# Two adaptively modulated transformer blocks with FFNs and mixed attention layers

A Trainium2 kernel in raw Bass, and a series of changes to it. Each change is traced through the code, then its result is given.

The kernel runs six stages, four FFNs and two mixing layers `mix1` and `mix2`, over 512 tokens of width 1024 held in SBUF. The sync engine streams weight slabs into `raw`, the Scalar engine copies each to `wh`, GpSimd forms the remainder `wl`, and the PE multiplies with both parts into two accumulator banks. The Scalar and Vector engines evacuate the banks, apply activations, softmax and norms, and build the modulation from pieces that are loaded into `adaw`, most of them during the FFN loops. Counting semaphores order the engines, and `Chain` makes an engine wait for its own earlier instructions. Buffers of the FFN and of the mixing layers share SBUF from the offset `shared` upward.

## The inputs

The reference program's inputs, by name, type and shape:

~~~text
x: float32 [1, 512, 1024]
c: float32 [1, 1024]
w_ada: float32 [1, 1024, 9216]
b_ada: float32 [1, 9216]
g_pre: float32 [1, 3, 1024]
g_post: float32 [1, 3, 1024]
w_gu1: float32 [1, 1024, 5632]
w_dn1: float32 [1, 2816, 1024]
w_gu2: float32 [1, 1024, 5632]
w_dn2: float32 [1, 2816, 1024]
w_in: float32 [1, 1024, 8224]
w_a2: float32 [1, 16, 512]
b_a: float32 [1, 512]
b_f: float32 [1, 16]
g_gla: float32 [1, 1024]
w_pa: float32 [1, 1024, 1024]
w_pb: float32 [1, 1024, 1024]
w_out: float32 [1, 1024, 1024]
c_2: float32 [1, 1024]
ada_w_2: float32 [1, 1024, 9216]
ada_b_2: float32 [1, 9216]
norm1_w_2: float32 [1, 1024]
ffn1_w_in_2: float32 [1, 1024, 5632]
ffn1_w_out_2: float32 [1, 2816, 1024]
norm2_w_2: float32 [1, 1024]
w_in_2: float32 [1, 1024, 5400]
cmp_k_pe_2: float32 [1, 32, 64]
cmp_k_w1_2: float32 [1, 2048, 128]
cmp_k_w2_2: float32 [1, 128, 64]
cmp_v_pe_2: float32 [1, 32, 64]
cmp_v_w1_2: float32 [1, 2048, 128]
cmp_v_w2_2: float32 [1, 128, 64]
ret_norm_w_2: float32 [1, 512]
w_nsa_up_2: float32 [1, 512, 1024]
w_ret_up_2: float32 [1, 512, 1024]
w_out_2: float32 [1, 1024, 1024]
norm3_w_2: float32 [1, 1024]
ffn2_w_in_2: float32 [1, 1024, 5632]
ffn2_w_out_2: float32 [1, 2816, 1024]
final_norm_w_2: float32 [1024]
~~~

## The kernel

This version passes the check below. Parts that the changes do not touch are left out, as marked.

~~~python
from contextlib import ExitStack
import numpy as np
import concourse.bass as bass
from concourse import mybir
ALU = mybir.AluOpType
ACT = mybir.ActivationFunctionType
AX = mybir.AxisListType
F32 = mybir.dt.float32
F32R = mybir.dt.float32r
BF16 = mybir.dt.bfloat16
I8 = mybir.dt.int8
P = 128
D = 1024
T = 512
DF = 2816
KT = D // P
FT = DF // P
TT = T // P
EPS = 1e-6
NEG = -1e30
HG = 4
FP = 8
NP = 4
NC = T // 16 - 1
LEVELS = (128, 64, 32, 16, 8, 4, 2)
COLS = {}
# ... lines 27 to 32 left out
NCOLS = _cols([("c1", 8), ("c2", 8), ("b_ada1", 72), ("b_ada2", 72), ("g_pre", 24), ("g_post", 24),
               ("norm1", 8), ("norm2", 8), ("norm3", 8), ("final", 8), ("b_a", 4), ("g_gla", 8),
               ("b_f", 1), ("ret_norm", 4)])
FFN_SLABS = 2 * FT + 3 * KT
NSA_LINKS = 28
RET_LINKS = 4
# ... lines 39 to 52 left out
STAGES = [("ffn", 0), ("mix1", 0), ("ffn", 1), ("ffn", 2), ("mix2", 0), ("ffn", 3)]
class Chain:
    def __init__(self, engine, sem):
        self.engine, self.sem, self.base, self.k, self.per, self.i = engine, sem, 0, 0, 0, 0
    def link(self, instruction):
        instruction.then_inc(self.sem, 1)
        self.k += 1
        self.engine.wait_ge(self.sem, self.base + self.k + self.per * self.i)
    def enter(self, i, per):
        self.base, self.k, self.per, self.i = self.base + self.k, 0, per, i
    def leave(self, runs):
        assert self.k == self.per, f"{self.k} links in the body, {self.per} said"
        self.base, self.k, self.per, self.i = self.base + self.per * runs, 0, 0, 0
def build(nc, A, stages=STAGES, last=True):
    phases, n_slabs = plan(stages)
    AP = bass.AP
    ds = bass.ds
    with ExitStack() as ctx:
        def sem(name):
            return ctx.enter_context(nc.semaphore(name))
        cursor = [nc.sbuf_base + (-nc.sbuf_base) % 64]
        def sb(name, shape, dt=F32):
            size = int(np.prod(shape[1:])) * {BF16: 2}.get(dt, 4)
            t = nc.alloc_sbuf_tensor_at(name, shape, dt, offset=cursor[0])
            cursor[0] += size + (-size) % 64
            assert cursor[0] <= nc.sbuf_usable_end, (name, cursor[0] - nc.sbuf_usable_end)
            return t
# ... lines 80 to 86 left out
        cursor[0] = h_end
        raw = sb("raw", [P, 2, KT, P])
        wh = [sb(f"w_hi{s}", [P, KT, P], F32R) for s in range(2)]
        wl = [sb(f"w_lo{s}", [P, KT, P], F32R) for s in range(2)]
        ssacc = sb("ssacc", [P, T])
        sq = sb("sq", [P, 2, T])
        rstd = sb("rstd", [P, T])
        ones = sb("ones", [P, P])
        ident = sb("ident", [P, P])
        cols = sb("cols", [P, NCOLS])
        silu_c = sb("silu_c", [P, 2, KT])
        mod = sb("mod", [P, 2, 72])
        pre_a = sb("pre_a", [P, KT])
        post_g = sb("post_g", [P, KT])
        epsc = sb("epsc", [P, 1])
        tick = sb("tick", [1, 8])
        wa2 = sb("wa2", [16, 4 * P])
        shared = cursor[0]
        act_h = sb("act_hi", [P, FT, T], F32R)
        act_l = sb("act_lo", [P, FT, T], F32R)
        sg = sb("sg", [P, T])
        prod = sb("prod", [P, T])
        adaw = sb("adaw", [P, 2, KT, 256])
        adac = sb("adac", [P, 2, 256])
        nu = sb("norm_u", [P, 2, T])
        nv = sb("norm_v", [P, 2, T])
        cursor[0] = shared
        oah = sb("oa_hi", [P, KT, T], F32R)
        oal = sb("oa_lo", [P, KT, T], F32R)
        fneg16 = sb("fneg16", [48, T])
        ob_at = cursor[0]
# ... lines 118 to 228 left out
        bank = [ctx.enter_context(nc.psum_tensor(f"bank{b}", [P, T], F32)) for b in range(8)]
        acc = bank[0:2]
        ST, SC0, SC1, SC2, TP, OV = bank[2:8]
        SC = [SC0, SC1]
        TB = [TP, ST]
# ... lines 234 to 269 left out
        hx, hz = hh[:], hl[:]
        def lin(c, n=0, i=0):
            return c + n * i if n else c
        def group_of(kind, n):
            return {("x", 0): 0, ("ffn", 0): 1, ("mix1", 0): 3, ("ffn", 1): 5, ("ffn", 2): 7,
                    ("mix2", 0): 8, ("ffn", 3): 9}[kind, n]
        def tile_evacuated(eng, m, n=0, i=0):
            eng.wait_ge(acc_free[m % 2], lin(m // 2 + 1, n // 2, i))
        block = ctx.enter_context(nc.Block())
        @block.sync
        def _(sp):
            W = A["slabs"]
            for c in range(2):
                sp.dma_start(raw[:, c], W[c]).then_inc(raw_in[c], 16)
            with sp.Fori(1, n_slabs // 2) as i:
                for s in range(2):
                    sp.wait_ge(lo_done, 2 * i + s - 1)
                    sp.dma_start(raw[:, s], W[ds(2 * i + s, 1)].rearrange("a p k n -> p (a k) n"))\
                      .then_inc(raw_in[s], 16)
            if n_slabs % 2:
                sp.wait_ge(lo_done, n_slabs - 2)
                sp.dma_start(raw[:, 0], W[n_slabs - 1]).then_inc(raw_in[0], 16)
        @block.gpsimd
        def _(pool):
            def low(s, c):
                pool.wait_ge(hi_done, c + 1)
                nc.gpsimd.tensor_tensor(wl[s][:], raw[:, s], wh[s][:], ALU.subtract).then_inc(lo_done, 1)
            with pool.Fori(0, n_slabs // 2) as i:
                for s in range(2):
                    low(s, 2 * i + s)
            if n_slabs % 2:
                low(0, n_slabs - 1)
        @block.scalar
        def _(act):
            chain = Chain(act, act_chain)
            def high(c, n=0, i=0):
                if c >= n_slabs and not n:
                    return
                act.wait_ge(raw_in[c % 2], lin(16 * (c // 2 + 1), 8 * n, i))
                if c >= 2:
                    act.wait_ge(slab_done, lin(c - 1, n, i))
                nc.scalar.activation(wh[c % 2][:], raw[:, c % 2], ACT.Copy).then_inc(hi_done, 1)
            def ada_load(g, n=0, i=0):
                if g >= 2:
                    act.wait_ge(ada_acc, lin(g - 1, n, i))
                piece = A["ada"][g] if not n else A["ada"][ds(lin(g, n, i), 1)].rearrange("a p k n -> p (a k) n")
                act.dma_start(adaw[:, g % 2], piece).then_inc(ada_in[g % 2], 16)
            def square(src, k, j, n=0, i=0):
                if 9 * k + j:
                    act.wait_ge(ssadd, lin(9 * k + j, n, i))
                nc.scalar.activation(sq[:, j % 2], src, ACT.Square).then_inc(sq_done, 1)
            def std(k):
                act.wait_ge(ss_sum, k + 1)
                nc.scalar.activation(rstd[:], ST[:], ACT.Sqrt, scale=1.0 / D, bias=epsc[:, 0:1]).then_inc(std_done, 1)
            def split_h(p, sh):
                for n in range(KT):
                    act.wait_ge(u_done, 8 * p + n + 1)
                    nc.scalar.activation(hh[:, n], nu[:, n % 2], ACT.Identity, scale=pre_a[:, n:n + 1],
                                         bias=sh[:, n:n + 1]).then_inc(hh_done, 1)
            def residual(block1, k):
                if block1:
                    std(k)
                    for n in range(KT):
                        act.wait_ge(x_done, 8 * [1, 3, 5].index(k) + n + 1)
                        square(x[:, n], k + 1, n)
            def out_tiles(c, m, per, block1, k):
                def pair(i, n):
                    for u in range(2):
                        for s in range(per):
                            cc = c + u * per + s
                            act.wait_ge(slab_done, lin(cc + 1, n, i))
                            high(cc + 2, n, i)
                        t = m + u
                        if block1:
                            square(acc[t % 2][:], k, u, 2 if n else 0, i)
                            j = ds(2 * i + u, 1) if n else ds(u, 1)
                            act_y = y[:, j].rearrange("p a t -> p (a t)")
                            nc.scalar.activation(act_y, acc[t % 2][:], ACT.Copy).then_inc(acc_free[t % 2], 1)
                        else:
                            tile_evacuated(act, t, 2 if n else 0, i)
                            j = ds(2 * i + u, 1)
                            square(x[:, j].rearrange("p a t -> p (a t)"), k, u, 2 if n else 0, i)
                end = c + KT * per == n_slabs
                with act.Fori(0, KT // 2 - (1 if end else 0)) as i:
                    pair(i, 2 * per)
                if end:
                    i = KT // 2 - 1
                    for u in range(2):
                        for s in range(per):
                            cc = c + 2 * per * i + u * per + s
                            act.wait_ge(slab_done, cc + 1)
                            high(cc + 2)
                        t = m + 2 * i + u
                        j = 2 * i + u
                        if block1:
                            square(acc[t % 2][:], k, j)
                            nc.scalar.activation(y[:, j], acc[t % 2][:], ACT.Copy).then_inc(acc_free[t % 2], 1)
                        else:
                            tile_evacuated(act, t)
                            square(x[:, j], k, j)
            def ffn(c, m, f):
                def unit(i, ada):
                    act.wait_ge(slab_done, lin(c + 1, 2, i))
                    high(c + 2, 2, i)
                    act.wait_ge(acc_free[(m + 1) % 2], (m + 1) // 2 + i)
                    nc.scalar.activation(sg[:], acc[m % 2][:], ACT.Silu).then_inc(acc_free[m % 2], 1)
                    act.wait_ge(slab_done, lin(c + 2, 2, i))
                    high(c + 3, 2, i)
                    tile_evacuated(act, m + 1, 2, i)
                    nc.scalar.activation(act_h[:, ds(i, 1)].rearrange("p a t -> p (a t)"), prod[:], ACT.Copy)\
                        .then_inc(prodhi, 1)
                    if ada is not None:
                        ada_load(ada + 2, 2, i)
                        ada_load(ada + 3, 2, i)
# ... lines 384 to 387 left out
                for first, runs, ada, load in ADA_RUNS[f]:
                    with act.Fori(first, first + runs) as i:
                        unit(i, ada if load else None)
                k = group_of("ffn", f)
                out_tiles(c + 2 * FT, m + 2 * FT, 3, f < 2, k)
                residual(f < 2, k)
            def step(c, n=0, i=0):
                act.wait_ge(slab_done, lin(c + 1, n, i))
                high(c + 2, n, i)
            def leave(dst, m, func=ACT.Copy, **kw):
                nc.scalar.activation(dst, acc[m % 2][:], func, **kw).then_inc(acc_free[m % 2], 1)
            def mix1(c, m, _):
                act.wait_ge(slab_done, c)
                act.wait_ge(h_done, 16)
                for dst, name in ((lmask, "lmask"), (segm, "segm")):
                    act.dma_start(dst[:], A[name]).then_inc(m1_in, 16)
                step(c)
                nc.scalar.activation(nar[:], acc[m % 2][0:48, :], ACT.Copy).then_inc(acc_free[m % 2], 1)
                tile_evacuated(act, m)
                chain.link(nc.scalar.activation(nar2[32:48, :], nar[32:48, :], ACT.Identity,
                                                bias=cols[32:48, COLS["b_f"]:COLS["b_f"] + 1]))
                chain.link(nc.scalar.activation(nar[32:48, :], nar2[32:48, :], ACT.Abs))
                chain.link(nc.scalar.activation(nar[32:48, :], nar[32:48, :], ACT.Exp, scale=-1.0))
                nc.scalar.activation(nar[32:48, :], nar[32:48, :], ACT.Ln, bias=1.0).then_inc(la_l, 1)
                for h in range(HG):
                    act.wait_ge(la_ready, h + 1)
                    b = COLS["b_a"] + h
                    nc.scalar.activation(lev[:, h], (SC0, SC1, SC2, TP)[h][:], ACT.Identity, bias=cols[:, b:b + 1]).then_inc(la_x, 1)
                act.wait_ge(la_x, HG)
                chain.link(nc.scalar.activation(lt4[:], lev[:, 0:HG], ACT.Abs))
                chain.link(nc.scalar.activation(lt4[:], lt4[:], ACT.Exp, scale=-1.0))
                nc.scalar.activation(lt4[:], lt4[:], ACT.Ln, bias=1.0).then_inc(la_l, 1)
                act.wait_ge(la_done, 1)
                act.dma_start(A["fneg_dram"], fneg16[32:48, :]).then_inc(f_stored, 16)
                c, m = c + 1, m + 1
                with act.Fori(0, HG) as i:
                    gla_head(c, m, i)
                c, m = c + 6 * HG, m + 6 * HG
                act.wait_ge(f_stored, 16)
                act.wait_ge(g_lo, 2 * HG)
                act.dma_start(identb[:], A["identb"]).then_inc(m1_in, 16)
                act.dma_start(trib[:], A["trib"]).then_inc(m1_in, 16)
                with act.Fori(0, FP) as i:
                    fox_pair(c, m, i)
                c, m = c + 4 * FP, m + 4 * FP
                act.wait_ge(f_lo, FP)
                with act.Fori(0, KT) as i:
                    step(c, 2, i)
                    act.wait_ge(acc_free[(m + 1) % 2], (m + 1) // 2 + i)
                    leave(sga1[:], m, ACT.Sigmoid)
                    step(c + 1, 2, i)
                c, m = c + 2 * KT, m + 2 * KT
                with act.Fori(0, KT // 2) as i:
                    for u in range(2):
                        step(c + u, 2, i)
                        act.wait_ge(p_sum, 2 * i + u + 1)
                        nc.scalar.activation(oah[:, ds(2 * i + u, 1)].rearrange("p a t -> p (a t)"), mt[:, u], ACT.Copy)\
                            .then_inc(p_hi, 1)
                c, m = c + KT, m + KT
                k = group_of("mix1", 0)
                out_tiles(c, m, 1, True, k)
                residual(True, k)
# ... lines 450 to 640 left out
        def _(dve):
            V = nc.vector
            chain = Chain(dve, dve_chain)
            def ada_sum(g, b, n=0, i=0):
                s = g % 2
                dve.wait_ge(ada_in[s], lin(16 * (g // 2 + 1), 8 * n, i))
                if g >= 2:
                    dve.wait_ge(ada_cols, lin(g - 1, n, i))
                chain.link(V.tensor_scalar(adac[:, s], adaw[:, s, 0], silu_c[:, b, 0:1], None, ALU.mult))
                for k in range(1, KT):
                    ins = V.scalar_tensor_tensor(adac[:, s], adaw[:, s, k], silu_c[:, b, k:k + 1], adac[:, s],
# ... lines 652 to 655 left out
            def ada_add(g, b, n=0, i=0):
                dve.wait_ge(ada_cols, lin(g + 1, n, i))
                at = 2 * (g - 36 * b)
                j = ds(lin(at, 2 * n, i), 2)
                jb = ds(lin(COLS["b_ada1"] + 72 * b + at, 2 * n, i), 2)
                V.tensor_tensor(mod[:, b, j], (TP if g % 2 == 0 else OV)[:, 0:2], cols[:, jb], ALU.add).then_inc(ada_mod, 1)
            def add_squares(k, j, n=0, i=0):
                dve.wait_ge(sq_done, lin(8 * k + j + 1, n, i))
                dve.wait_ge(ssadd, lin(9 * k + j + 1, n, i))
                V.tensor_tensor(ssacc[:], ssacc[:], sq[:, j % 2], ALU.add).then_inc(ssadd, 1)
            def clear_squares(k):
# ... lines 667 to 669 left out
            def reciprocal_std(k):
                dve.wait_ge(std_done, k + 1)
                chain.link(V.reciprocal(rstd[:], rstd[:]))
# ... lines 673 to 677 left out
                def u(n):
                    V.tensor_tensor(nu[:, n % 2], x[:, n], rstd[:], ALU.mult).then_inc(u_done, 1)
# ... lines 680 to 688 left out
            def set_post(b, v, half, gain):
                gate = mod[:, b, 24 * v + 16:24 * v + 24]
                if gain is not None:
                    chain.link(V.scalar_tensor_tensor(post_g[:], gate, half, cols[:, gain:gain + KT], ALU.mult, ALU.mult))
                else:
                    chain.link(V.tensor_scalar(post_g[:], gate, half, None, ALU.mult))
            def out_tiles(c, m, per, block1, k):
                clear_squares(k)
                with dve.Fori(0, KT // 2) as i:
                    for u in range(2):
                        t = m + u
                        if not block1:
                            dve.wait_ge(slab_done, lin(c + (u + 1) * per, 2 * per, i))
                            j = ds(2 * i + u, 1)
                            xj = x[:, j].rearrange("p a t -> p (a t)")
                            V.scalar_tensor_tensor(xj, acc[t % 2][:], post_g[:, j], xj, ALU.mult, ALU.add)\
                                .then_inc(acc_free[t % 2], 1)
                        add_squares(k, u, 2, i)
            def residual(block1, k):
                if not block1:
                    return
                reciprocal_std(k)
                clear_squares(k + 1)
                base = 8 * [1, 3, 5].index(k)
                for n in range(KT):
                    chain.link(V.scalar_tensor_tensor(nu[:, n % 2], y[:, n], post_g[:, n:n + 1], rstd[:], ALU.mult, ALU.mult))
                    V.tensor_tensor(x[:, n], x[:, n], nu[:, n % 2], ALU.add).then_inc(x_done, 1)
                    if n:
                        add_squares(k + 1, n - 1)
                add_squares(k + 1, KT - 1)
            def ffn(c, m, f):
                def unit(i, ada, b):
                    if ada is not None:
                        ada_sum(ada, b, 2, i)
                        ada_sum(ada + 1, b, 2, i)
                    dve.wait_ge(slab_done, lin(c + 2, 2, i))
                    tile_evacuated(dve, m, 2, i)
                    dve.wait_ge(prodhi, FT * f + i)
                    dve.wait_ge(prodlo, FT * f + i)
                    V.tensor_tensor(prod[:], acc[(m + 1) % 2][:], sg[:], ALU.mult)\
                        .then_inc(acc_free[(m + 1) % 2], 1)
                    if ada is not None:
                        ada_add(ada, b, 2, i)
                        ada_add(ada + 1, b, 2, i)
                    tile_evacuated(dve, m + 1, 2, i)
                    dve.wait_ge(prodhi, FT * f + i + 1)
                    j = ds(i, 1)
                    V.tensor_tensor(act_l[:, j].rearrange("p a t -> p (a t)"), prod[:],
                                    act_h[:, j].rearrange("p a t -> p (a t)"), ALU.subtract).then_inc(prodlo, 1)
                for first, runs, ada, load in ADA_RUNS[f]:
                    with dve.Fori(first, first + runs) as i:
                        b = 0 if ada is not None and ada < 36 else 1
                        chain.enter(i - first, 14 if ada is not None else 0)
                        unit(i, ada, b)
                    chain.leave(runs)
                b, v = ((0, 0), (0, 2), (1, 0), (1, 2))[f]
                set_post(b, v, 0.5, COLS["g_post"] + 8 * v if b == 0 else None)
                k = group_of("ffn", f)
                out_tiles(c + 2 * FT, m + 2 * FT, 3, f < 2, k)
                residual(f < 2, k)
            def holds_waits(n):
                V.memset(tick[:, n % 8:n % 8 + 1], 0.0)
            def mix1(c, m, _):
                dve.wait_ge(m1_in, 32)
                dve.wait_ge(la_l, 1)
                chain.link(V.scalar_tensor_tensor(nar2[32:48, :], nar2[32:48, :], 0.0, nar[32:48, :], ALU.min, ALU.subtract))
                chain.link(V.memset(fneg16[32:48, :], 1.0))
                chain.link(V.tensor_tensor_scan(nar[32:48, :], fneg16[32:48, :], nar2[32:48, :], 0.0, ALU.mult, ALU.subtract))
                V.tensor_copy(fneg16[32:48, :], nar[32:48, :]).then_inc(la_done, 1)
                dve.wait_ge(la_l, 2)
                chain.link(V.scalar_tensor_tensor(lt4[:], lev[:, 0:HG], 0.0, lt4[:], ALU.min, ALU.subtract))
                chain.link(V.tensor_scalar(lt4[:], lt4[:], 1.0 / 16.0, None, ALU.mult))
                for h in range(HG):
                    ins = V.tensor_tensor_scan(lac[:, h], segm[:], lt4[:, h], 0.0, ALU.mult, ALU.add)
                chain.link(ins)
                c, m = c + 1, m + 1
                with dve.Fori(0, HG) as i:
                    chain.enter(i, 4)
                    gla_head(c, m, i)
                chain.leave(HG)
                c, m = c + 6 * HG, m + 6 * HG
                with dve.Fori(0, FP) as i:
                    chain.enter(i, 8)
                    fox_pair(c, m, i)
                chain.leave(FP)
                c, m = c + 4 * FP, m + 4 * FP
                set_post(0, 1, 1.0, COLS["g_post"] + 8)
                with dve.Fori(0, KT) as i:
                    dve.wait_ge(slab_done, c + 2 + 2 * i)
                    tile_evacuated(dve, m, 2, i)
                    V.tensor_tensor(mg[:, ds(i, 1)].rearrange("p a t -> p (a t)"), acc[(m + 1) % 2][:], sga1[:], ALU.mult)\
                        .then_inc(acc_free[(m + 1) % 2], 1)
                c, m = c + 2 * KT, m + 2 * KT
                with dve.Fori(0, KT // 2) as i:
                    for u in range(2):
                        j = ds(2 * i + u, 1)
                        flat = lambda b: b[:, j].rearrange("p a t -> p (a t)")
                        dve.wait_ge(slab_done, c + u + 1 + 2 * i)
                        dve.wait_ge(p_lo, 2 * i + u)
                        V.tensor_tensor(mt[:, u], acc[(m + u) % 2][:], flat(sgb), ALU.mult).then_inc(acc_free[(m + u) % 2], 1)
                        tile_evacuated(dve, m + u, 2, i)
                        V.tensor_tensor(mt[:, u], mt[:, u], flat(mg), ALU.add).then_inc(p_sum, 1)
                        dve.wait_ge(p_sum, 2 * i + u + 1)
                        dve.wait_ge(p_hi, 2 * i + u + 1)
                        V.tensor_tensor(flat(oal), mt[:, u], flat(oah), ALU.subtract).then_inc(p_lo, 1)
                c, m = c + KT, m + KT
                k = group_of("mix1", 0)
                out_tiles(c, m, 1, True, k)
                residual(True, k)
            def gla_head(c, m, i):
# ... lines 799 to 816 left out
                    V.tensor_tensor(lv[:, :, b // 2:], lv[:, :, b // 2:], qv[:, :, b // 2:], ALU.mult)
                    ins = V.tensor_tensor(lv[:, :, :b // 2], lv[:, :, :b // 2], kv[:, :, :b // 2], ALU.mult)
                ins.then_inc(g_lev_ready, 1)
                dve.wait_ge(g_cross_exp, i + 1)
                V.tensor_tensor(qp[:], gq[:], eq[:], ALU.mult)
                chain.link(V.tensor_tensor(kp[:], gk[:], ek[:], ALU.mult))
                V.tensor_scalar(k0[:], kp[:, 0:P], eq[:, 2 * P - 1:2 * P], None, ALU.mult)
                V.tensor_copy(qc[:, 0:P], qp[:, 2 * P:3 * P])
                V.tensor_scalar(qc[:, P:2 * P], qp[:, 3 * P:4 * P], eq[:, 3 * P - 1:3 * P], None, ALU.mult).then_inc(g_cross_ready, 1)
                for e in range(2):
                    dve.wait_ge(g_vT, 2 * i + e + 1)
                    V.tensor_copy(vtok[:, :, P * e:P * (e + 1)], (TP, OV)[e][:].rearrange("p (k q) -> p k q", q=P)).then_inc(g_vtok, 1)
                for l in range(len(LEVELS) + 1):
                    dve.wait_ge(g_scores, 8 * i + l + 1)
                    dve.wait_ge(g_picked, 8 * i + l)
                    holds_waits(l)
                    V.copy_predicated(adiag[:], lmask[:, l:l + 1].to_broadcast([P, TT, P]),
                                      SC[l % 2][:].rearrange("p (k q) -> p k q", q=P)).then_inc(g_picked, 1)
                dve.wait_ge(g_osq, 2 * i + 2)
                dve.wait_ge(g_osum, i)
                V.tensor_tensor(osum[:], osq[:, 0], osq[:, 1], ALU.add).then_inc(g_osum, 1)
                dve.wait_ge(g_std, i + 1)
                chain.link(V.reciprocal(rstd[:], rstd[:]))
                dve.wait_ge(g_lo, 2 * i)
                for e in range(2):
                    ins = V.scalar_tensor_tensor(og[:, e], (OV, TP)[e][:], gsel[:, e:e + 1], rstd[:], ALU.mult, ALU.mult)
                    ins.then_inc(g_read, 1)
                dve.wait_ge(g_read, 2 * i + 2)
                tile_evacuated(dve, m + 4, 6, i)
                tile_evacuated(dve, m + 5, 6, i)
                for e in range(2):
                    V.tensor_tensor(og[:, e], og[:, e], sr[:, e], ALU.mult).then_inc(g_gated, 1)
                dve.wait_ge(g_gated, 2 * i + 2)
                for e in range(2):
                    dve.wait_ge(g_hi, 2 * i + e + 1)
                    j = ds(2 * i + e, 1)
                    V.tensor_tensor(oal[:, j].rearrange("p a t -> p (a t)"), og[:, e],
                                    oah[:, j].rearrange("p a t -> p (a t)"), ALU.subtract).then_inc(g_lo, 1)
            def fox_pair(c, m, i):
                dve.wait_ge(f_vT, i + 1)
                V.tensor_copy(fvtok[:], SC2[:].rearrange("p (k q) -> p k q", q=P)).then_inc(f_vtok, 1)
                dve.wait_ge(fneg_in, 16 * i + 16)
                for n in range(8 + 1):
                    if n < 8:
                        w = P * (n % 4 + 1)
                        dve.wait_ge(f_s, 8 * i + n + 1)
                        if n >= 4:
                            dve.wait_ge(f_t, 8 * i + n - 3)
                        holds_waits(n)
                        V.tensor_tensor_reduce(out=pb[:, n % 4, 0:w], in0=SC[n % 2][:, 0:w], in1=fneg[:, n // 4, 0:w],
                                               scale=-1.0, scalar=3e38, op0=ALU.add, op1=ALU.min,
                                               accum_out=nm[:, n:n + 1]).then_inc(f_sm, 1)
                    if n >= 1:
                        j = n - 1
                        w = P * (j % 4 + 1)
                        dve.wait_ge(f_e, 8 * i + j + 1)
                        chain.link(V.reciprocal(ri[:, j:j + 1], rs[:, j:j + 1]))
                        V.tensor_scalar(pb[:, j % 4, 0:w], pb[:, j % 4, 0:w], ri[:, j:j + 1], None, ALU.mult).then_inc(f_p, 1)
                dve.wait_ge(f_hi, i + 1)
                j = ds(i, 1)
                V.tensor_tensor(obl[:, j].rearrange("p a t -> p (a t)"), OV[:], obh[:, j].rearrange("p a t -> p (a t)"),
                                ALU.subtract).then_inc(f_lo, 1)
            def mix2(c, m, _):
                dve.wait_ge(m2_in, 96)
# ... lines 881 to 904 left out
                c, m = c + 4 * NP, m + 4 * NP
                set_post(1, 1, 1.0, None)
                c, m = c + 4, m + 4
                with dve.Fori(0, KT // 2) as i:
# ... lines 909 to 922 left out
                c, m = c + KT, m + 2 * KT
                out_tiles(c, m, 1, False, group_of("mix2", 0))
            def nsa_pair(c, m, i):
                dve.wait_ge(n_p, 16 * i)
# ... lines 927 to 935 left out
                def cmp_scale(a):
                    dve.wait_ge(n_ce, 2 * i + a + 1)
                    chain.link(V.tensor_reduce(csum[:], cb[:], AX.X, ALU.add))
                    chain.link(V.reciprocal(csum[:], csum[:]))
                    chain.link(V.tensor_tensor(csum[:], csum[:], gcur[:, a, 0], ALU.mult))
                    chain.link(V.tensor_tensor(csum[:], csum[:], cvalid[:], ALU.mult))
                    V.tensor_tensor(cb[:], cb[:], csum[:].rearrange("p (t o) -> p t o", o=1).to_broadcast([P, TT, NC]), ALU.mult)\
                        .then_inc(n_cp, 1)
                cmp_shift(0)
                for n in range(16 + 1):
                    if n < 16:
                        w = P * (n % 4 + 1)
                        dve.wait_ge(n_s, 16 * i + n + 1)
                        if n >= 4:
                            dve.wait_ge(n_t, 16 * i + n - 3)
                        holds_waits(n)
                        V.tensor_tensor_reduce(out=npb[:, n % 4, 0:w], in0=SC[n % 2][:, 0:w], in1=causal[:, T - w:T],
                                               scale=-1.0, scalar=3e38, op0=ALU.add, op1=ALU.min,
                                               accum_out=nnm[:, n:n + 1]).then_inc(n_sm, 1)
                    if n >= 1:
                        j = n - 1
                        w = P * (j % 4 + 1)
                        dve.wait_ge(n_e, 16 * i + j + 1)
                        chain.link(V.reciprocal(nri[:, j:j + 1], nrs[:, j:j + 1]))
                        V.tensor_scalar(npb[:, j % 4, 0:w], npb[:, j % 4, 0:w], nri[:, j:j + 1],
                                        gcur[:, j // 8, 1 + (j // 4) % 2, j % 4:j % 4 + 1], ALU.mult, ALU.mult).then_inc(n_p, 1)
                    if n == 1:
                        cmp_scale(0)
                    if n == 5:
                        cmp_shift(1)
                    if n == 6:
# ... lines 967 to 1028 left out
        def _(pe):
            MM = nc.tensor.matmul
            def bank_free(m, n=0, i=0):
                if m >= 2:
                    pe.wait_ge(acc_free[m % 2], lin(m // 2, n // 2, i))
            def slab(c, out, xh, xl, n=0, i=0, tiles=range(KT), first=True, end=True, signal=True, wait=True):
                if wait:
                    pe.wait_ge(lo_done, lin(c + 1, n, i))
                s = c % 2
                for j, k in enumerate(tiles):
                    a, b = xh(k), xl(k)
                    MM(out, wh[s][:, k], a, start=first and j == 0, stop=False)
                    MM(out, wh[s][:, k], b, start=False, stop=False)
                    ins = MM(out, wl[s][:, k], a, start=False, stop=end and j == len(tiles) - 1)
                if signal:
                    ins.then_inc(slab_done, 1)
            def of(h, l, at=0):
                return (lambda k: h[:, k + at]), (lambda k: l[:, k + at])
            def sum_squares(k):
                pe.wait_ge(ssadd, 9 * (k + 1))
                MM(ST[:], ones[:], ssacc[:], start=True, stop=True).then_inc(ss_sum, 1)
            def ada_columns(g, n=0, i=0):
                s = g % 2
                pe.wait_ge(ada_acc, lin(g + 1, n, i))
                if g >= 2:
                    pe.wait_ge(ada_mod, lin(g - 1, n, i))
                b = (TP, OV)[s]
                MM(b[:, 0:1], adac[:, s, 0:P], ones[:, 0:1], start=True, stop=True)
                MM(b[:, 1:2], adac[:, s, P:2 * P], ones[:, 0:1], start=True, stop=True).then_inc(ada_cols, 1)
            def out_tiles(c, m, per, xh, xl, k):
                with pe.Fori(0, KT // 2) as i:
                    for u in range(2):
                        bank_free(m + u, 2, i)
                        for s in range(per):
                            tiles = range(min(KT, FT - KT * s)) if per > 1 else range(KT)
                            a, b = of(xh, xl, KT * s)
                            slab(c + u * per + s, acc[(m + u) % 2][:], a, b, 2 * per, i, tiles, s == 0, s == per - 1)
                sum_squares(k)
                if k in (1, 3, 5):
                    sum_squares(k + 1)
            def ffn(c, m, f):
                for first, runs, ada, load in ADA_RUNS[f]:
                    with pe.Fori(first, first + runs) as i:
                        for u in range(2):
# ... lines 1073 to 1078 left out
                            slab(c + u, acc[(m + u) % 2][:], *of(hh, hl), 2, i)
                        if ada is not None:
                            ada_columns(ada, 2, i)
                            ada_columns(ada + 1, 2, i)
                pe.wait_ge(prodlo, FT * (f + 1))
                out_tiles(c + 2 * FT, m + 2 * FT, 3, act_h, act_l, group_of("ffn", f))
            def mix1(c, m, _):
                bank_free(m)
                slab(c, acc[m % 2][:], *of(hh, hl))
                tile_evacuated(pe, m)
                for h in range(HG):
                    MM((SC0, SC1, SC2, TP)[h][:], wa2[0:16, P * h:P * (h + 1)], nar[0:16, :], start=True, stop=True)\
                        .then_inc(la_ready, 1)
                pe.wait_ge(la_x, HG)
                c, m = c + 1, m + 1
                with pe.Fori(0, HG) as i:
                    gla_head(c, m, i)
                c, m = c + 6 * HG, m + 6 * HG
                with pe.Fori(0, FP) as i:
                    fox_pair(c, m, i)
                c, m = c + 4 * FP, m + 4 * FP
                with pe.Fori(0, KT) as i:
                    bank_free(m, 2, i)
                    slab(c, acc[m % 2][:], *of(hh, hl), 2, i)
                    bank_free(m + 1, 2, i)
                    slab(c + 1, acc[(m + 1) % 2][:], *of(oah, oal), 2, i)
                c, m = c + 2 * KT, m + 2 * KT
                pe.wait_ge(f_lo, FP)
                with pe.Fori(0, KT // 2) as i:
                    for u in range(2):
                        bank_free(m + u, 2, i)
                        slab(c + u, acc[(m + u) % 2][:], *of(obh, obl), 2, i)
                c, m = c + KT, m + KT
                pe.wait_ge(p_lo, KT)
                out_tiles(c, m, 1, oah, oal, group_of("mix1", 0))
            def gla_head(c, m, i):
# ... lines 1115 to 1146 left out
                for e in range(2):
                    out = (OV, TP)[e]
                    def v(s):
                        return vtok[:, s, P * e:P * (e + 1)]
# ... lines 1151 to 1155 left out
                    MM(out[:, 3 * P:4 * P], v(2), ac0[:, 3 * P:4 * P], start=False, stop=False, skip_group_check=True)
                    MM(out[:, 3 * P:4 * P], v(3), adiag[:, 3], start=False, stop=True, skip_group_check=True).then_inc(g_o, 1)
                pe.wait_ge(g_osum, i + 1)
                MM(SC0[:], ones[:], osum[:], start=True, stop=True).then_inc(g_ss, 1)
            def fox_pair(c, m, i):
# ... lines 1161 to 1171 left out
                for n in range(8 + 2 + 2):
                    if n < 8:
# ... lines 1174 to 1178 left out
                        MM(SC[n % 2][:, 0:w], fq[h, P * t:w], fk[h, 0:w], start=True, stop=False)
                        MM(SC[n % 2][:, P * t:w], identb[:], trib[:], start=False, stop=True).then_inc(f_s, 1)
                    if 2 <= n < 10:
                        j = n - 2
# ... lines 1183 to 1200 left out
            def mix2(c, m, _):
# ... lines 1202 to 1245 left out
                with pe.Fori(0, KT // 2) as i:
                    for u in range(2):
                        t = m + 2 * u
                        bank_free(t, 4, i)
                        slab(c + u, acc[t % 2][:], *of(onh, onl), 2, i, range(NP), signal=False)
                        bank_free(t + 1, 4, i)
                        slab(c + u, acc[(t + 1) % 2][:], *of(orh, orl, -NP), 2, i, range(NP, 2 * NP), wait=False)
                c, m = c + KT, m + 2 * KT
                pe.wait_ge(q_lo, KT)
                out_tiles(c, m, 1, mh2, ml2, group_of("mix2", 0))
            def nsa_pair(c, m, i):
# ... lines 1257 to 1259 left out
                def half(a):
                    return slice(64 * a, 64 * (a + 1))
# ... lines 1262 to 1270 left out
                def cmp_values(a):
                    pe.wait_ge(n_cte, 2 * i + a + 1)
                    if a == 0:
                        pe.wait_ge(n_lo, i)
                    MM(OV[half(a), :], vctok[:, a], ct[:], start=True, stop=False, skip_group_check=True)
                cmp_scores(0)
                for n in range(16 + 4):
# ... lines 1278 to 1302 left out
                    if n % 4 == 3 and n >= 7:
# ... lines 1304 to 1306 left out
                        for k in range(TT):
                            ins = MM(OV[half(a), P * k:T], (vstok, vwtok)[br][:, k, half(a)], npt[:, g % 2, k, P * k:T],
                                     start=False, stop=br == 1 and k == TT - 1, skip_group_check=True)
                        if g == 3:
                            ins.then_inc(n_o, 1)
# ... lines 1312 to 1344 left out
                           skip_group_check=True).then_inc(r_pv, 1)
                pe.wait_ge(r_ro, i + 1)
                MM(SC2[:], rblk[:], ro[:], start=True, stop=True).then_inc(r_mean, 1)
                pe.wait_ge(r_sq, i + 1)
                MM(TP[:], rblk[:], rsq[:], start=True, stop=True).then_inc(r_var, 1)
            pe.wait_ge(ready, 1)
            sum_squares(0)
            for g in range(8):
                ada_columns(g)
            p = 0
            for kind, c, m, n in phases:
                pe.wait_ge(h_done, 8 * (p + 1))
                {"ffn": ffn, "mix1": mix1, "mix2": mix2}[kind](c, m, n)
                p += 1
ADA_RUNS = {
    0: [(0, 13, 8, True), (13, 1, 8, False), (14, 8, None, False)],
    1: [(0, 17, 36, True), (17, 1, 36, False), (18, 4, None, False)],
    2: [(0, 22, None, False)],
    3: [(0, 22, None, False)],
}
PRE_GROUP = [0, 2, 4, 6, 7, 8, 9]
PRE_MOD = [(0, 0), (0, 1), (0, 2), (1, 0), (1, 1), (1, 2)]
PRE_GAIN = [COLS["g_pre"], COLS["g_pre"] + 8, COLS["g_pre"] + 16, COLS["norm1"], COLS["norm2"], COLS["norm3"]]
def _tiles(w):
    rows, n = w.shape
    k = -(-rows // D)
    padded = np.zeros((k * D, n), np.float32)
    padded[:rows] = w
    return padded.reshape(k, KT, P, n // P, P).transpose(3, 0, 2, 1, 4).reshape(-1, P, KT, P)
def _ffn_slabs(w_gu, w_dn):
    gu = _tiles(w_gu)
    both = np.stack([gu[:FT], gu[FT:]], 1).reshape(-1, P, KT, P)
    return [both, _tiles(w_dn)]
def _interleave(*lists):
    runs = len(lists[0][0]) // lists[0][1]
    return np.concatenate([s[i * k:(i + 1) * k] for i in range(runs) for s, k in lists])
# ... lines 1381 to 1392 left out
def _split_cols(w, widths):
    return np.split(w, np.cumsum(widths)[:-1], axis=1)
# ... lines 1395 to 1408 left out
def _ada_pieces(w):
    return w.reshape(KT, P, 36, 256).transpose(2, 1, 0, 3)
def _constants():
    f = np.float32
    c = {"ident": np.eye(P, dtype=f)}
    p, j = np.arange(P)[:, None], np.arange(P)[None, :]
    levels = [((p // b == j // b) & (p % b < b // 2) & (j % b >= b // 2)) for b in LEVELS] + [p == j]
    c["lmask"] = np.stack(levels, 1).astype(np.int32)
# ... lines 1417 to 1420 left out
    c["causal"] = np.concatenate([np.zeros((P, T - P), f), tri], 1)
    t = np.arange(T).reshape(TT, P).T[:, :, None]
    end = (np.arange(NC) * 16 + 31)[None, None, :]
    c["cmask"] = np.where(end <= t, 0, NEG).astype(f)
    c["cvalid"] = (t[:, :, 0] >= 31).astype(f)
    inv = (f(10000.0) ** (-np.arange(32, dtype=f) / f(32))).astype(f)
    ang = (np.arange(T, dtype=f)[None, :] * np.tile(inv, 4)[:, None]).astype(f)
# ... lines 1428 to 1434 left out
    c["rblk"] = np.kron(np.eye(2), np.full((64, 64), 1 / 64)).astype(f)
    g = np.log1p(-2.0 ** (-5.0 - np.arange(8)))[:, None, None]
    diff = np.arange(T)[None, None, :] - np.arange(P)[None, :, None]
    c["rdec"] = np.where(diff >= 0, np.exp(g * np.maximum(diff, 0)), 0).astype(f)
    return c
def _layout(i):
    def c(v):
        return np.asarray(v, np.float32).reshape(-1, P).T
# ... lines 1443 to 1466 left out
def kernel(**inputs):
    import concourse.bacc as bacc
    from concourse.bass_utils import run_bass_kernel_spmd
    arrays = _layout({k: np.asarray(v) for k, v in inputs.items()})
    nc = bacc.Bacc("TRN2", target_bir_lowering=False, num_devices=1)
    tensors = {k: nc.dram_tensor(k + "_dram", v.shape, mybir.dt.from_np(v.dtype), kind="ExternalInput").ap()
               for k, v in arrays.items()}
    tensors["out"] = nc.dram_tensor("out_dram", (P, KT, T), F32, kind="ExternalOutput").ap()
    tensors["fneg_dram"] = nc.dram_tensor("fneg_scratch", (16, T), F32, kind="Internal").ap()
# ... lines 1476 to 1480 left out
~~~

## The check

Each version is built for the chip and then run in the instruction-level simulator with its race detector on. The run must end, and the outputs must be finite and agree with the reference within bounds. A version can fail by a data race (a PSUM bank conflict among them), a semaphore race, a deadlock, NaN or inf, wrong values, a read of memory that it has not written, or a refusal by the build. The simulator fills memory that was never written with NaN and refuses most reads of bytes that still belong to an earlier tile.

## Change 1, to the kernel above

~~~diff
--- before.py
+++ after.py
@@ -99,7 +99,6 @@
         pre_a = sb("pre_a", [P, KT])
         post_g = sb("post_g", [P, KT])
         epsc = sb("epsc", [P, 1])
-        tick = sb("tick", [1, 8])
         wa2 = sb("wa2", [16, 4 * P])
         shared = cursor[0]
         act_h = sb("act_hi", [P, FT, T], F32R)
@@ -746,8 +745,6 @@
                 k = group_of("ffn", f)
                 out_tiles(c + 2 * FT, m + 2 * FT, 3, f < 2, k)
                 residual(f < 2, k)
-            def holds_waits(n):
-                V.memset(tick[:, n % 8:n % 8 + 1], 0.0)
             def mix1(c, m, _):
                 dve.wait_ge(m1_in, 32)
                 dve.wait_ge(la_l, 1)
@@ -829,7 +826,6 @@
                 for l in range(len(LEVELS) + 1):
                     dve.wait_ge(g_scores, 8 * i + l + 1)
                     dve.wait_ge(g_picked, 8 * i + l)
-                    holds_waits(l)
                     V.copy_predicated(adiag[:], lmask[:, l:l + 1].to_broadcast([P, TT, P]),
                                       SC[l % 2][:].rearrange("p (k q) -> p k q", q=P)).then_inc(g_picked, 1)
                 dve.wait_ge(g_osq, 2 * i + 2)
@@ -862,7 +858,6 @@
                         dve.wait_ge(f_s, 8 * i + n + 1)
                         if n >= 4:
                             dve.wait_ge(f_t, 8 * i + n - 3)
-                        holds_waits(n)
                         V.tensor_tensor_reduce(out=pb[:, n % 4, 0:w], in0=SC[n % 2][:, 0:w], in1=fneg[:, n // 4, 0:w],
                                                scale=-1.0, scalar=3e38, op0=ALU.add, op1=ALU.min,
                                                accum_out=nm[:, n:n + 1]).then_inc(f_sm, 1)
@@ -948,7 +943,6 @@
                         dve.wait_ge(n_s, 16 * i + n + 1)
                         if n >= 4:
                             dve.wait_ge(n_t, 16 * i + n - 3)
-                        holds_waits(n)
                         V.tensor_tensor_reduce(out=npb[:, n % 4, 0:w], in0=SC[n % 2][:, 0:w], in1=causal[:, T - w:T],
                                                scale=-1.0, scalar=3e38, op0=ALU.add, op1=ALU.min,
                                                accum_out=nnm[:, n:n + 1]).then_inc(n_sm, 1)
~~~

The change removes the `tick` buffer and `holds_waits`, so no one-element `memset` stands between the waits and the `copy_predicated` or `tensor_tensor_reduce` that follows them in `gla_head`, `fox_pair` and `nsa_pair`. Two things are to be checked: whether the waits just ahead of those instructions still hold them back without the `memset`, and whether nothing else in the kernel depends on `tick` or its place in SBUF.

In `gla_head` the lines `dve.wait_ge(g_scores, 8 * i + l + 1)` and `dve.wait_ge(g_picked, 8 * i + l)` remain, and in `fox_pair` and `nsa_pair` so do the waits on `f_s`, `f_t`, `n_s` and `n_t`. The Vector engine works its stream in order, so a wait stops whatever comes next. That was the `memset`, with the reader queued behind it. Now it is `copy_predicated` or `tensor_tensor_reduce` itself, held to the same counts. For `adiag`, each of the eight passes raises `g_picked` once and pass `l` needs `8 * i + l`, so all earlier updates have completed.

The `memset` had no `then_inc` and was no `chain.link`. The eight links of `chain.enter(i, 8)` are the eight reciprocals of `fox_pair`, so no count shifts. `tick` took 32 bytes, rounded to 64. Without it `wa2` and `shared` move down 64 bytes and stay on 64-byte boundaries. `act_h` and, after `cursor[0] = shared`, `oah` both start from the moved value, so their overlay is unchanged.

Verdict: it passes the check.

Result: the version passed the check.

## Change 2, on top of change 1

~~~diff
--- before.py
+++ after.py
@@ -1351,7 +1351,7 @@
                 {"ffn": ffn, "mix1": mix1, "mix2": mix2}[kind](c, m, n)
                 p += 1
 ADA_RUNS = {
-    0: [(0, 13, 8, True), (13, 1, 8, False), (14, 8, None, False)],
+    0: [(0, 14, 8, True), (14, 8, None, False)],
     1: [(0, 17, 36, True), (17, 1, 36, False), (18, 4, None, False)],
     2: [(0, 22, None, False)],
     3: [(0, 22, None, False)],
~~~

The change merges the first two entries of `ADA_RUNS[0]` into one of 14 runs that all load, so the run at `i` = 13 now also calls `ada_load` for pieces 36 and 37. Two things are to be checked: whether pieces 36 and 37 are each loaded once, as the `ada_in` counts in `ada_sum` require, and whether `adaw` keeps them intact through `mix1` until `ada_sum` reads them.

At `i` = 13, `ada_load(ada + 2, 2, i)` loads piece `lin(10, 2, 13)` = 36, and the next call loads 37. The version it starts from loads 10 to 35 and 38 to 71 in these loops, yet FFN 1 sums 36 first, so its load stands on another line and the new one is a second. `ada_sum` of 36 waits for `ada_in[0]` at 16 * (36 // 2 + 1) = 304. The even pieces 0 to 34 give 288 and the new load, issued before `mix1`, gives 304, so the wait holds the read for no later load.

`adaw` lies 94,208 to 110,592 bytes above `shared`. After `cursor[0] = shared`, the buffers of `mix1` are laid over that region. Its loops keep `oah`, `oal`, `obh`, `obl`, `sgb` and `mg` together, eight 512-column tiles each, 98,304 bytes if all are fp32 as `oah` is, which reaches into `adaw`. In FFN 1 `ada_sum` therefore reads `adaw[:, 0]` while bytes of it belong to one of these buffers. Later waits are also met one load early, but this read comes first.

Verdict: it reads memory that it has not written, or goes out of bounds.

Result: the version read memory that it had not written, or went out of bounds.

~~~text
RuntimeError: Attempt to read data for sbuf tensor adaw_74 (id: 31) accessed memory that's potentially conflicting with
  - mg_122 (line 76, 
~~~

## Change 3, on top of change 1

~~~diff
--- before.py
+++ after.py
@@ -99,6 +99,7 @@
         pre_a = sb("pre_a", [P, KT])
         post_g = sb("post_g", [P, KT])
         epsc = sb("epsc", [P, 1])
+        tick = sb("tick", [1, 8])
         wa2 = sb("wa2", [16, 4 * P])
         shared = cursor[0]
         act_h = sb("act_hi", [P, FT, T], F32R)
@@ -745,6 +746,8 @@
                 k = group_of("ffn", f)
                 out_tiles(c + 2 * FT, m + 2 * FT, 3, f < 2, k)
                 residual(f < 2, k)
+            def holds_waits():
+                V.memset(tick[:], 0.0)
             def mix1(c, m, _):
                 dve.wait_ge(m1_in, 32)
                 dve.wait_ge(la_l, 1)
@@ -826,6 +829,7 @@
                 for l in range(len(LEVELS) + 1):
                     dve.wait_ge(g_scores, 8 * i + l + 1)
                     dve.wait_ge(g_picked, 8 * i + l)
+                    holds_waits()
                     V.copy_predicated(adiag[:], lmask[:, l:l + 1].to_broadcast([P, TT, P]),
                                       SC[l % 2][:].rearrange("p (k q) -> p k q", q=P)).then_inc(g_picked, 1)
                 dve.wait_ge(g_osq, 2 * i + 2)
@@ -858,6 +862,7 @@
                         dve.wait_ge(f_s, 8 * i + n + 1)
                         if n >= 4:
                             dve.wait_ge(f_t, 8 * i + n - 3)
+                        holds_waits()
                         V.tensor_tensor_reduce(out=pb[:, n % 4, 0:w], in0=SC[n % 2][:, 0:w], in1=fneg[:, n // 4, 0:w],
                                                scale=-1.0, scalar=3e38, op0=ALU.add, op1=ALU.min,
                                                accum_out=nm[:, n:n + 1]).then_inc(f_sm, 1)
@@ -943,6 +948,7 @@
                         dve.wait_ge(n_s, 16 * i + n + 1)
                         if n >= 4:
                             dve.wait_ge(n_t, 16 * i + n - 3)
+                        holds_waits()
                         V.tensor_tensor_reduce(out=npb[:, n % 4, 0:w], in0=SC[n % 2][:, 0:w], in1=causal[:, T - w:T],
                                                scale=-1.0, scalar=3e38, op0=ALU.add, op1=ALU.min,
                                                accum_out=nnm[:, n:n + 1]).then_inc(n_sm, 1)
~~~

The change brings back `tick` and `holds_waits`, now without an argument, so that every call clears all eight elements of `tick` where the kernel above cleared one. Two things are to be checked: whether each `memset` of `tick` is ordered after the previous one in `gla_head`, `fox_pair` and `nsa_pair`, and whether the waits before each call still guard the `copy_predicated` or `tensor_tensor_reduce` behind it.

Each call writes all of `tick`, and `memset` raises no semaphore. A later `memset` is ordered only if the Vector stream has waited, directly or through another engine's signal, for something queued behind the earlier one, or has an explicit drain between the two. In `gla_head` pass `l + 1` waits for `g_picked` at `8 * i + l + 1`, raised by the `copy_predicated` behind `memset` `l`, so that place is ordered. In `fox_pair` a pass from `n` = 2 on follows the previous pass's `chain.link(V.reciprocal(...))`, whose wait covers the `memset` before it.

At `n` = 0 the branch `if n >= 1` is skipped, so there is no link. Pass 1 then waits only for `f_s` at `8 * i + 2`, which the PE raises for scores in `SC1`. The `memset` of pass 1 is thus a second write of the same eight floats, unordered with the first.

The waits still hold the `memset` and the reader queued behind it. In its printed lines `nsa_pair` has the same gap, but `mix1` runs before `mix2`. A chip would not be harmed, since both writes store zeros; only the detector's rule is broken.

Verdict: it fails with a data race.

Result: the version failed with a data race.

~~~text
RaceCondition: Single-core race (core 0)
WRITE(tick_69) without proper synchronization with prior op WRITE(tick_69) which is DVE instruction #727, but this WRITE is only synchronized with DVE instructions through #725.
Prior Instruction I-2785 : DVE Memset wait:S[f_s]>=R[DVE_tmp_2782] out=[dt.float32@tick_69_set:[[8, 1], [1, 8]]] mode=Const constant=0 
Current Instruction I-2790 : DVE Memset wait:S[f_s]>=R[DVE_tmp_2787] out=[dt.float32@tick_69_set:[[8, 1], [1, 8]]] mode=Const constant=0 
~~~

## Change 4, to the kernel above

~~~diff
--- before.py
+++ after.py
@@ -829,7 +829,6 @@
                 for l in range(len(LEVELS) + 1):
                     dve.wait_ge(g_scores, 8 * i + l + 1)
                     dve.wait_ge(g_picked, 8 * i + l)
-                    holds_waits(l)
                     V.copy_predicated(adiag[:], lmask[:, l:l + 1].to_broadcast([P, TT, P]),
                                       SC[l % 2][:].rearrange("p (k q) -> p k q", q=P)).then_inc(g_picked, 1)
                 dve.wait_ge(g_osq, 2 * i + 2)
~~~

The change drops the `holds_waits(l)` call in `gla_head`, so `copy_predicated` directly follows the waits on `g_scores` and `g_picked`, while `fox_pair` and `nsa_pair` keep their calls. Two things are to be checked: whether `copy_predicated` reads `SC[l % 2]` only after `g_scores` reaches its count, and whether each update of `adiag` starts only after `g_picked` shows the previous one finished.

`dve.wait_ge(g_scores, 8 * i + l + 1)` stands in the Vector engine's own stream. With the call gone, the next engine instruction is `copy_predicated`, the reader of `SC[l % 2]`, so the wait that held the `memset` holds the reader itself. A head has `len(LEVELS) + 1` = 8 passes, and pass `l` asks for one more than `8 * i + l`, which is its own score signal. The read starts after that signal.

All eight passes write `adiag` on one engine. The Trainium skill's page on VectorE says that back-to-back Vector instructions do not make dependent data safe without a semaphore. Here `.then_inc(g_picked, 1)` fires on completion, and pass `l` waits for `8 * i + l`: pass 0 needs every pass of earlier heads, pass 7 needs seven more. Each update therefore finds its predecessor finished. The dropped `memset` wrote only `tick`, raised nothing and was no `chain.link`, so the four links of `chain.enter(i, 4)` and all semaphore counts stay as they are.

Verdict: it passes the check.

Result: the version passed the check.

## Change 5, to the kernel above

~~~diff
--- before.py
+++ after.py
@@ -862,7 +862,6 @@
                         dve.wait_ge(f_s, 8 * i + n + 1)
                         if n >= 4:
                             dve.wait_ge(f_t, 8 * i + n - 3)
-                        holds_waits(n)
                         V.tensor_tensor_reduce(out=pb[:, n % 4, 0:w], in0=SC[n % 2][:, 0:w], in1=fneg[:, n // 4, 0:w],
                                                scale=-1.0, scalar=3e38, op0=ALU.add, op1=ALU.min,
                                                accum_out=nm[:, n:n + 1]).then_inc(f_sm, 1)
~~~

The change drops the `holds_waits(n)` call in `fox_pair`, so `tensor_tensor_reduce` directly follows the waits on `f_s` and, from `n` = 4, `f_t`. Two things are to be checked: whether `tensor_tensor_reduce` reads `SC[n % 2]` only after `f_s` reaches its count, and whether it overwrites `pb[:, n % 4]` only after `f_t` shows the earlier contents consumed.

The PE raises `f_s` on the second matmul of a score tile, `MM(SC[n % 2][:, P * t:w], identb[:], trib[:], ...)`, and its matmuls complete in program order, so the signal covers both. There are eight tiles per pair, and pass `n` waits for `8 * i + n + 1`, its own tile. The next instruction in the Vector stream is now `tensor_tensor_reduce`, so this wait stops the reader directly, where before it stopped the `memset` queued ahead of it.

From `n` = 4 the second wait asks for `f_t` at `8 * i + n - 3`, which counts tile `n - 4` of the pair. That tile used slot `(n - 4) % 4`, the same as `n % 4`, and the write of `pb[:, n % 4]` stands behind this wait. Passes 0 to 3 follow the previous pair's `dve.wait_ge(f_hi, i + 1)`, passed before its output in `OV` is read. The `memset` raised no semaphore and was no link, so the eight reciprocals still make the eight links of `chain.enter(i, 8)`.

Verdict: it passes the check.

Result: the version passed the check.

## Change 6, to the kernel above

~~~diff
--- before.py
+++ after.py
@@ -1357,7 +1357,7 @@
                 {"ffn": ffn, "mix1": mix1, "mix2": mix2}[kind](c, m, n)
                 p += 1
 ADA_RUNS = {
-    0: [(0, 13, 8, True), (13, 1, 8, False), (14, 8, None, False)],
+    0: [(0, 14, 8, True), (14, 8, None, False)],
     1: [(0, 17, 36, True), (17, 1, 36, False), (18, 4, None, False)],
     2: [(0, 22, None, False)],
     3: [(0, 22, None, False)],
~~~

The change replaces the 13-run loading entry and the one-run non-loading entry of `ADA_RUNS[0]` by one entry of 14 loading runs, which adds `ada_load` calls for pieces 36 and 37. Two things are to be checked: whether `adaw` holds those pieces undisturbed across `mix1` until their `ada_sum`, and whether each piece raises `ada_in` exactly once, so that later waits match the loads they name.

`adaw` stands behind `act_h`, `act_l`, `sg` and `prod`: 2 * 45,056 + 2 * 2,048 = 94,208 bytes above `shared`, and 16,384 long. `cursor[0] = shared` then lays the buffers of `mix1` over the FFN's. `mix1` holds `oah`, `oal`, `obh`, `obl`, `sgb` and `mg` together, eight 512-column tiles each. Not all their declarations are printed; in fp32 that is 98,304 bytes, so the set runs into `adaw`. The new calls at `i` = 13 load pieces `lin(10, 2, 13)` = 36 and 37 before `mix1`, and FFN 1 sums them after it.

`ada_sum` of 36 waits for `ada_in[0]` at 16 * 19 = 304. The even pieces 0 to 34 give 288 and the early load makes it 304, so the wait is met and names no load after `mix1`. The Vector engine reads `adaw[:, 0]` while bytes of it belong to one of the buffers of `mix1`. The kernel above also needs 304 there, though its printed loops skip 36 and 37, so it loads them on another line. Each of these two pieces now raises `ada_in` twice, and later waits are met one load early, but only after this read.

Verdict: it reads memory that it has not written, or goes out of bounds.

Result: the version read memory that it had not written, or went out of bounds.

~~~text
RuntimeError: Attempt to read data for sbuf tensor adaw_75 (id: 32) accessed memory that's potentially conflicting with
  - mg_123 (line 76, 
~~~
